# Transformer layer with three attention kinds, gated FFN and embedding gate

A Trainium2 kernel in Tile, and a series of changes to it. Each change is traced through the code, then its result is given.

The kernel splits the fp32 operands of its projections into a high and a low float32r part and forms each of these products on PE with three matmuls into PSUM banks from `gpsum` and `mpsum`, four slots each. `run_groups` walks a flat list of `Group`, `Product` and `Half` steps. Each `tick()` advances every background generator in `bg` by one yield, and so writes loads, splits, transposes and stores in between the matmuls. Activations share 69 `pages` slots, weights pass through `raw`, `wh` and `wl`, and intermediate results go to DRAM tiles such as `hdd`, `hd2` and `ppd`. Tile supplies the semaphores, while `tc.manual_schedule()` keeps each engine's program in the written order.

## The inputs

The reference program's inputs, by name, type and shape:

~~~text
x: float32 [1, 512, 2048]
p: float32 [1, 1, 512, 256]
attn_norm: float32 [1, 2048]
w_in: float32 [1, 2048, 6662]
fox_bf: float32 [1, 6]
lb_logits: float32 [1, 512]
hgrn_onorm: float32 [1, 128]
fox_qnorm: float32 [1, 128]
fox_knorm: float32 [1, 128]
moba_qnorm: float32 [1, 128]
moba_knorm: float32 [1, 128]
w_out: float32 [1, 2048, 2048]
ffn_norm: float32 [1, 2048]
w_gate: float32 [1, 2048, 5632]
w_up: float32 [1, 2048, 5632]
conv_w: float32 [1, 3, 5632]
conv_b: float32 [1, 5632]
w_down: float32 [1, 5632, 2048]
ple_norm: float32 [1, 2048]
w_ple_gate: float32 [1, 2048, 2048]
w_ple_proj: float32 [1, 256, 2048]
~~~

## The kernel

This version passes the check below. Parts that the changes do not touch are left out, as marked.

~~~python
import math
from contextlib import ExitStack
import concourse.bass as bass
import concourse.tile as tile
from concourse import mybir
from concourse._compat import with_exitstack
from concourse.masks import make_identity
F32 = mybir.dt.float32
F32R = mybir.dt.float32r
I32 = mybir.dt.int32
AF = mybir.ActivationFunctionType
ALU = mybir.AluOpType
AX = mybir.AxisListType
P = 128
T = 512
NT = T // P
D = 2048
KT = D // P
NB = 512
A_H, B_H, C_H = 4, 6, 6
D_FF = 5632
NJ = D_FF // NB
PLE = 256
EPS = 1e-6
TINY = 1e-30
NEG = -1e30
QSCALE = 128 ** -0.5
AQ, AFC, AI, AG = 0, 512, 1024, 1536
BQ, BK, BV, BF_ = 2048, 2816, 3584, 4352
CQ, CK, CV = 4358, 5126, 5894
CHUNK = 1056
class Group:
    def __init__(self, form, w, rows, cols, act, kts, evac, need=None, kpg=4, kpc=2, kgs=None, banks="gggg"):
        self.form, self.w, self.rows, self.cols, self.act = form, w, rows, cols, act
        self.n = sum(n for _, n in cols)
        self.evac = evac
        self.need = need
        self.kgs = kgs or [kts[i : i + kpg] for i in range(0, len(kts), kpg)]
        self.kpc = kpc
        self.banks = banks
        self.ps = None
# ... lines 42 to 48 left out
):
    nc = tc.nc
    PE, ACT, DVE, POOL, SP = nc.tensor, nc.scalar, nc.vector, nc.gpsimd, nc.sync
# ... lines 52 to 54 left out
    wpool = ctx.enter_context(tc.tile_pool(name="wpool", bufs=4))
    pages = ctx.enter_context(tc.tile_pool(name="pages", bufs=69))
    cpool = ctx.enter_context(tc.tile_pool(name="cpool", bufs=1))
    spool = ctx.enter_context(tc.tile_pool(name="spool", bufs=40))
    dpool = ctx.enter_context(tc.tile_pool(name="dpool", bufs=1, space=bass.MemoryType.DRAM))
    gpsum = ctx.enter_context(tc.tile_pool(name="gpsum", bufs=4, space=bass.MemoryType.PSUM))
    mpsum = ctx.enter_context(tc.tile_pool(name="mpsum", bufs=4, space=bass.MemoryType.PSUM))
    bctx = ExitStack()
    bpool = bctx.enter_context(tc.tile_pool(name="bpool", bufs=1))
    ctx.enter_context(tc.manual_schedule())
    xp_ = {}
    def open_xpool():
        bctx.close()
        xp_["p"] = ctx.enter_context(tc.tile_pool(name="xpool", bufs=2, reuse_waits="tile"))
    def xtile(tag):
        return xp_["p"].tile([P, 1024], F32, tag=tag, name=name(tag))
    uid = [0]
    def name(s):
        uid[0] += 1
        return f"{s}_{uid[0]}"
    def page(s="pg", dt=F32):
        return pages.tile([P, NB], dt, tag="pg", name=name(s))
    def small(s="sm"):
        return spool.tile([P, 16], F32, tag="sm", name=name(s))
    def const(shape, s, dt=F32):
        return cpool.tile(shape, dt, tag=s, name=s)
    def mbank():
        return mpsum.tile([P, NB], F32, tag="m", name=name("m"))
# ... lines 83 to 89 left out
    def rsqrt(y, a, n):
        t = small("nt")
        POOL.tensor_tensor(y[:, :n], a[:, :n], neghalf[:, :n], op=ALU.pow)
        POOL.tensor_tensor(t[:, :n], y[:, :n], y[:, :n], op=ALU.mult)
        POOL.tensor_tensor(t[:, :n], t[:, :n], a[:, :n], op=ALU.mult)
        POOL.tensor_scalar(t[:, :n], t[:, :n], -0.5, 1.5, op0=ALU.mult, op1=ALU.add)
        POOL.tensor_tensor(y[:, :n], y[:, :n], t[:, :n], op=ALU.mult)
# ... lines 97 to 99 left out
    def tick():
        for g in list(bg):
            try:
                next(g)
            except StopIteration:
                bg.remove(g)
    def after(gen):
        def g():
            yield
            yield from gen
        bg.append(g())
    def drain(*gens):
        for g in gens:
            while g in bg:
                try:
                    next(g)
                except StopIteration:
                    bg.remove(g)
    chunks = []
    wstate = {"dma": 0, "split": 0, "pre": 0, "raws": 0}
    def raw_tile():
        wstate["raws"] += 1
        return wpool.tile([P, CHUNK], F32, tag="raw", name=name("raw"), bufs=3)
    def split_into(c, src, m):
        h = wpool.tile([P, CHUNK], F32R, tag="wh", name=name("wh"), bufs=4)
        l = wpool.tile([P, CHUNK], F32R, tag="wl", name=name("wl"), bufs=4)
        c.h_, c.l_ = h[:, :m], l[:, :m]
        ACT.copy(c.h_, src)
        DVE.tensor_tensor(c.l_, src, c.h_.bitcast(F32), op=ALU.subtract)
    class Chunk:
        raw_need = 1
        look = 3
        early = False
        def clear(self):
            return True
        def __init__(self, g, kts):
            self.g, self.kts, self.nk = g, kts, len(kts)
# ... lines 137 to 148 left out
        def pre(self):
            pass
        def split(self):
            m = self.nk * self.g.n
            split_into(self, self.raw[:, :m], m)
            self.raw = None
            wstate["raws"] -= 1
    class Pair:
        def __init__(self, w, ct, done):
            self.w, self.ct, self.done = w, ct, done
        def block(self, t, r, c):
            n0 = (self.ct + c) * P
            v = self.w.rearrange("(m r p) n -> r p m n", r=2, p=P)[r]
            SP.dma_start(t[:, :1024].rearrange("p (m n) -> p m n", m=8), v[:, :, n0 : n0 + P])
    OPERAND = dict(P1="A11", P2="A12", P3="S4", P4="A22", P5="S1", P6="S2", P7="S3")
    class Product:
        look = 4
        early = True
        def clear(self):
            return True
        def __init__(self, pair, kind):
            self.pair, self.kind = pair, kind
            self.raw_need = 1 if kind in ("P1", "P5", "P2") else 0
# ... lines 172 to 201 left out
        def split(self):
            p_ = self.pair
            src = dict(
                P1=lambda: p_.b11, P2=lambda: p_.b21, P3=lambda: p_.b22, P4=lambda: p_.t2, P5=lambda: p_.t1,
                P6=lambda: p_.t2, P7=lambda: p_.t3,
            )[self.kind]()
            split_into(self, src[:, :1024], 1024)
    class Half:
        look = 4
        def __init__(self, c, kind, h, after):
            self.c, self.kind, self.h, self.after = c, kind, h, after
            self.raw_need = 1 if kind in ("P5", "P2") else 0
            self.early = (c.c, kind, h) != (0, "P5", 1)
            self.ready = False
        def clear(self):
            return self.after is None or self.after.ready
        def block(self, t, r, s):
            n0 = self.c.c * NB + s * 256
            v = self.c.w.rearrange("(m r p) n -> r p m n", r=2, p=P)[r][:, 4 * self.h : 4 * self.h + 4, n0 : n0 + 256]
            SP.dma_start(t[:, :1024].rearrange("p (m n) -> p m n", m=4), v)
# ... lines 222 to 246 left out
        def split(self):
            g, h = self.c, self.h
            src = dict(P2=g.b21, P7=g.b12, P3=g.b22).get(self.kind, g.b1)[h]
            split_into(self, src[:, :1024], 1024)
            self.ready = True
            if self.kind == "P7":
                wstate["raws"] -= 1
    class Columns:
        def __init__(self, w, c):
            self.w, self.c = w, c
            self.b1, self.b12, self.b21, self.b22 = ([None] * 2 for _ in range(4))
            self.s = {}
            self.res = {}
    def advance_dma(upto, must=False):
        while wstate["dma"] < min(upto, len(chunks)):
            c = chunks[wstate["dma"]]
            if wstate["raws"] + c.raw_need > 3 or not c.clear():
                assert not must
                return
            c.dma()
            wstate["dma"] += 1
# ... lines 268 to 279 left out
    def run_group(g, i, kts, cs, nxt):
# ... lines 281 to 287 left out
        for b in range(nb):
            if b < len(nxt):
                advance_split(nxt[b].i + 1)
            if i == 0:
                g.ps[b] = gpsum.tile([P, NB], F32, tag="g", name=name("g")) if g.banks[b] == "g" else mbank()
# ... lines 293 to 321 left out
    def run_product(c, ks):
        p_, kind = c.pair, c.kind
        if c.need:
            c.need(ks)
        advance_split(products[0, "P1"].i + 4 if ks[-1] < 7 else c.i + 3)
        m = T // 2
        if ks[0] > 0:
            pass
        elif kind == "P1":
            p_.x = gpsum.tile([P, NB], F32, tag="g", name=name("x"))
        elif kind == "P2":
            p_.y = mbank()
        elif kind == "P5":
            p_.z = mbank()
        ps = dict(P1="x", P6="x", P7="x", P4="x", P2="y", P5="z", P3="z")[kind]
        ps = getattr(p_, ps)[:, :m]
        st = kind in ("P1", "P2", "P5")
        vh = c.h_.rearrange("p (k n) -> p k n", k=8)
        vl = c.l_.rearrange("p (k n) -> p k n", k=8)
        for k in ks:
            ah, al = sop[OPERAND[kind], k]
            PE.matmul(ps, vh[:, k, :], ah, start=st and k == 0, stop=False, skip_group_check=not st)
            PE.matmul(ps, vh[:, k, :], al, start=False, stop=False, skip_group_check=not st)
            PE.matmul(ps, vl[:, k, :], ah, start=False, stop=k == 7, skip_group_check=not st)
            if k == 3:
                tick()
        while later:
            later.pop(0)()
        if ks[-1] == 7:
            later.append(lambda: evac_product(p_, kind))
        tick()
    def evac_product(p_, kind):
# ... lines 354 to 361 left out
        elif kind == "P2":
            p_.u = [page("pu") for _ in range(2)]
            DVE.tensor_tensor(p_.u[0][:, :m], p_.y[:, :m], p_.s1, op=ALU.add)
        elif kind == "P7":
            ACT.copy(p_.s1, x)
            DVE.tensor_tensor(p_.u[1][:, m:], p_.z[:, :m], p_.s1, op=ALU.add)
        elif kind == "P4":
            ACT.copy(p_.u[0][:, m:], x)
        elif kind == "P3":
            DVE.tensor_tensor(p_.u[1][:, :m], p_.z[:, :m], p_.s2, op=ALU.add)
            p_.done(p_)
    def run_half(c):
# ... lines 374 to 376 left out
        advance_split(c.i + 3)
        if kind == "P7" and h == 0 and g.c == 0:
            while later:
                later.pop(0)()
        if h == 0 and kind == "P1":
            g.x = gpsum.tile([P, NB], F32, tag="g", name=name("x"))
        elif h == 0 and kind == "P2":
            g.y = mbank()
        elif h == 0 and kind == "P5":
            g.z = mbank()
        ps = getattr(g, dict(P1="x", P6="x", P7="x", P4="x", P2="y", P5="z", P3="z")[kind])
        st = kind in ("P1", "P2", "P5")
        vh = c.h_.rearrange("p (k n) -> p k n", k=4)
        vl = c.l_.rearrange("p (k n) -> p k n", k=4)
        end = (g.c, kind, h) == (3, "P4", 1)
        for k, t in [(k, t) for t in range(2) for k in range(4)] if end else [(k, t) for k in range(4) for t in range(2)]:
            ah, al = eop[OPERAND[kind], 4 * h + k]
            o, a = ps[:, t * 256 : t * 256 + 256], slice(t * P, t * P + P)
            f = st and h == 0 and k == 0 and t == 0
            skip = t == 1 or not st
            PE.matmul(o, ah[:, a], vh[:, k, :], start=f, stop=False, skip_group_check=skip)
            PE.matmul(o, ah[:, a], vl[:, k, :], start=False, stop=False, skip_group_check=skip)
            PE.matmul(o, al[:, a], vh[:, k, :], start=False, stop=h == 1 and k == 3, skip_group_check=skip)
            if (k, t) == (1, 1):
                tick()
            if end and k == 3:
                while later:
                    later.pop(0)()
                for _ in finish_ple(g, page("pu"), 1, 0, g.x, [t]):
                    pass
        if end:
            return
        while later:
            later.pop(0)()
        if h == 1:
            later.append(lambda: evac_half(g, kind))
        tick()
    def evac_half(g, kind):
        if kind in ("P1", "P6", "P7"):
            g.s[kind] = page("ps")
            ACT.copy(g.s[kind], g.x)
        if kind in ("P2", "P7", "P3"):
            q, a, th, s = dict(P2=(g.__dict__.get("y"), "P1", 0, 0), P7=(g.z, "P7", 1, 1), P3=(g.z, "P6", 0, 1))[kind]
            u = page("pu")
            DVE.tensor_tensor(u, q, g.s[a], op=ALU.add)
            after(finish_ple(g, u, th, s, u, [0, 1]))
        elif kind == "P4":
            bg.append(finish_ple(g, page("pu"), 1, 0, g.x, [0, 1]))
    eop = {}
    sop = {}
    products = {}
    def run_groups(on_start=None):
        flat = []
        for g in groups:
            if isinstance(g, Half):
                flat.append((g, 0, None, [g]))
                continue
            if isinstance(g, tuple):
                c, ks = g
                if ks[0] == 0:
                    c.i = len(chunks)
                    chunks.append(c)
                flat.append((c, 0, ks, [c]))
                continue
            for i, kts in enumerate(g.kgs):
                cs = []
                for a in range(0, len(kts), g.kpc):
                    c = Chunk(g, kts[a : a + g.kpc])
                    c.i = len(chunks)
                    chunks.append(c)
                    cs.append(c)
                flat.append((g, i, kts, cs))
        chunks[:] = []
        for g, i, kts, cs in flat:
            for c in cs:
                if c not in chunks[-8:]:
                    c.i = len(chunks)
                    chunks.append(c)
        on_start()
        for n, (g, i, kts, cs) in enumerate(flat):
            nxt = flat[n + 1][3] if n + 1 < len(flat) else []
            if isinstance(g, Group) and nxt and not isinstance(nxt[0], Chunk):
                nxt = [f[3][0] for f in flat[n + 1 : n + 4]]
            if isinstance(g, Product):
                run_product(g, kts)
            elif isinstance(g, Half):
                run_half(g)
            else:
                run_group(g, i, kts, cs, nxt)
        while later:
            later.pop(0)()
        while bg:
            tick()
    def rows_to_columns(parts, t):
# ... lines 471 to 484 left out
    def rows(ap, r):
        return ap.rearrange("o (r c) -> (o r) c", c=P) if r > 1 else ap
    xp = [[None] * 4 for _ in range(4)]
    xk = [None] * 4
    def load_xk(kt):
        xk[kt] = page("x").rearrange("p (t c) -> p t c", t=4)
        SP.dma_start(xk[kt], x[:, kt * P : kt * P + P].rearrange("(t p) c -> p t c", p=P))
    def load_x(c):
        for t in range(NT):
            xp[t][c] = page("x")
            SP.dma_start(xp[t][c], x[t * P : t * P + P, c * NB : c * NB + NB])
    g_attn = const([P, KT], "g_attn")
    gains = const([P, 41], "gains")
    def load_g_attn():
        load_xk(0)
        raw = page("ga")
        DVE.memset(raw[:, :P], 0.0)
        ACT.dma_start(raw[:KT, :P], rows(attn_norm, KT))
        ACT.activation(warm, neghalf[:, 0:1], AF.Copy)
        ps = mbank()
        PE.transpose(ps[:, :P], raw[:, :P], ident)
        DVE.tensor_copy(g_attn, ps[:, :KT])
    def load_gains():
        yield
        yield from rows_to_columns(
            [
                (rows(ffn_norm, KT), KT), (rows(ple_norm, KT), KT), (rows(lb_logits, A_H), A_H), (hgrn_onorm, 1),
# ... lines 512 to 517 left out
        yield
    g_ffn, g_ple, lbl = gains[:, 0:KT], gains[:, KT : 2 * KT], gains[:, 32:36]
    g_on, g_fq, g_fk, g_mq, g_mk = (gains[:, 36 + i : 37 + i] for i in range(5))
    state = {}
    class Act:
# ... lines 523 to 531 left out
        def get(self, kt):
            return self.h[kt], self.l[kt]
        def turn(self, kt, src):
            c, o = kt // 4, (kt % 4) * P
            ps = mbank()
            for t in range(NT):
                s = src[t][c][:, o : o + P] if c or src is not xp else xk[kt][:, t, :]
                PE.transpose(ps[:, t * P : t * P + P], s, ident)
            self.h[kt], self.l[kt] = page("ah", F32R), page("al", F32R)
            gk = self.gain[:, kt : kt + 1]
            ACT.activation(self.h[kt], ps, AF.Copy, scale=gk)
# ... lines 543 to 546 left out
        def stat(self, t, c, src):
            junk = page("junk")
            ACT.activation(junk, src[t][c], AF.Square, accum_out=self.ss[:, t, 3 + c : 4 + c])
        def finish(self):
            a = small("a")
            DVE.tensor_reduce(a[:, :4], self.ss, axis=AX.X, op=ALU.add)
            POOL.tensor_scalar(a[:, :4], a[:, :4], 1.0 / D, EPS, op0=ALU.mult, op1=ALU.add)
            rsqrt(self.rstd, a, 4)
            self.stats = 1
        def broadcast(self):
            dg = page("dg")
            for t in range(NT):
                DVE.tensor_scalar(dg[:, t * P : t * P + P], ident, self.rstd[:, t : t + 1], None, op0=ALU.mult)
            for _ in range(2 if self is aT else 6):
                yield
            ps = mbank()
            for t in range(NT):
                PE.matmul(ps[:, t * P : t * P + P], ones, dg[:, t * P : t * P + P], start=True, stop=True)
            self.rb = page("rb") if self is aT else const([P, NB], "rb")
            yield
            DVE.tensor_copy(self.rb, ps)
        def stat_gen(self, src, c):
            for t in range(NT):
                self.stat(t, c, src)
                yield
        def turn_gen(self, src, c):
            yield
            for k in range(4):
                self.turn(4 * c + k, src)
                yield
        def finish_gen(self, rb):
            self.finish()
            yield
            if rb:
                yield from self.broadcast()
                yield
    aT, cT, eT = Act(g_attn), Act(g_ffn), Act(g_ple)
    def need_turned(act):
        def need(kts):
            while act.done <= kts[-1]:
                assert bg
                tick()
        return need
    lb, oml = const([P, A_H], "lb"), const([P, A_H], "oml")
    def lower_bounds():
# ... lines 592 to 598 left out
        DVE.tensor_tensor(lb, e[:, :n], e[:, :n], op=ALU.subtract)
        DVE.tensor_scalar(oml, lb, -1.0, 1.0, op0=ALU.mult, op1=ALU.add)
    a_q, a_f, a_k, a_v, a_g = ([None] * 4 for _ in range(5))
    mix = [None] * KT
    mixh, mixl = [None] * KT, [None] * KT
    lvl = {}
    def level_masks():
        for h in (1, 2, 4, 8, 16, 32, 64):
# ... lines 607 to 619 left out
            if key == 0:
                state["mi"] = pages.tile([P, NB], I32, tag="pg", name=name("mi"))
# ... lines 622 to 625 left out
    def evac_ai(b, ps):
        a_v[b] = page("av")
        ACT.activation(a_v[b], ps, AF.Copy, scale=aT.rstd[:, b : b + 1])
    def evac_aq(b, ps):
        a_q[b] = page("aq")
        DVE.tensor_tensor(a_q[b], ps, aT.rb, op=ALU.mult)
        ACT.activation(a_q[b], a_q[b], AF.Silu)
# ... lines 633 to 644 left out
    def evac_ag(b, ps):
        a_g[b] = page("ag")
        ACT.activation(a_g[b], ps, AF.Silu, scale=aT.rstd[:, b : b + 1])
# ... lines 648 to 758 left out
    def fox_constants():
        fox["bf"] = const([P, B_H], "bf")
        SP.dma_start(fox["bf"], fox_bf.to_broadcast([P, B_H]))
        fox["z"] = const([P, 4, B_H], "foxz")
        yield
    def fox_gates():
# ... lines 765 to 790 left out
        fox["d"] = dpool.tile([B_H, T], F32, tag="fd", name="fd")
# ... lines 792 to 800 left out
    def moba_constants():
        di, dm = pages.tile([P, NB], I32, tag="pg", name="di"), page("dm")
# ... lines 803 to 809 left out
    def evac_qk(u, key):
        def evac(b, ps):
            t = page("nat")
            ACT.copy(t, ps)
            u.setdefault(key, [None] * 4)[b] = t
            if b == 3:
                g = prep(u, key)
                u["prep" + key] = g
                bg.append(g)
        return evac
    def evac_v(u, lo, n, gates=False, last=True):
        def evac(b, ps):
            v = u.setdefault("v", [None] * 4)
# ... lines 823 to 891 left out
    def attention(u):
# ... lines 893 to 908 left out
        def split(h):
            parts[h] = []
            for t in (u["qT"][h], u["kT"][h]):
                th, tl = page("th", F32R), page("tl", F32R)
                ACT.copy(th, t)
                DVE.tensor_tensor(tl, t, th.bitcast(F32), op=ALU.subtract)
                parts[h] += [th, tl]
# ... lines 916 to 970 left out
        def normalise(n):
            h, i = tiles[n]
            b, s = Pt[n][:, : (i + 1) * P], sums.pop(n)
            DVE.reciprocal(s[:, 2:3], s[:, 1:2])
            DVE.tensor_scalar(b, b, s[:, 2:3], None, op0=ALU.mult)
        def turn(n):
            h, i = tiles[n]
            Tp[n] = mbank()
            for j in range(i + 1):
                PE.transpose(Tp[n][:, j * P : j * P + P], Pt[n][:, j * P : j * P + P], ident)
            Pt[n] = None
        def turned(n):
            h, i = tiles[n]
            if i == 0:
                pts[h] = [bpool.tile([P, 4, T], F32R, tag=s, name=name(s)) for s in ("pth", "ptl")]
            ph, pl = (t[:, : i + 1, i * P : i * P + P] for t in pts[h])
            src = Tp.pop(n)[:, : (i + 1) * P].rearrange("p (j t) -> p j t", t=P)
            ACT.copy(ph, src)
            DVE.tensor_tensor(pl, src, ph.bitcast(F32), op=ALU.subtract)
# ... lines 990 to 1040 left out
    def split_mix(kts):
        for kt in kts:
            mixh[kt], mixl[kt] = page("mh", F32R), page("ml", F32R)
            ACT.copy(mixh[kt], mix[kt])
            DVE.tensor_tensor(mixl[kt], mix[kt], mixh[kt].bitcast(F32), op=ALU.subtract)
            mix[kt] = None
            yield
    hp = [[None] * 4 for _ in range(4)]
    def load_h(c):
        for t in range(NT):
            hp[t][c] = page("h")
            SP.dma_start(hp[t][c], x[t * P : t * P + P, c * NB : c * NB + NB])
            yield
    def evac_o1(c):
        def evac(b, ps):
            DVE.tensor_tensor(hp[b][c], ps, hp[b][c], op=ALU.add)
        return evac
# ... lines 1058 to 1072 left out
    def operands_all():
        for kps in ((0, 1), (2, 3), (4, 5), (6,), (7,)):
            while kps[-1] not in ready:
                yield
            yield from operands(kps, g_ffn, sop)
            state["operands"] = kps[-1]
    def stats_store(c):
        while state["operands"] < 2 * c + 1:
            yield
        for t in range(NT):
            cT.stat(t, c, hp)
            hd[t, c] = dpool.tile([P, NB], F32, tag=name("hd"), name=name("hd"))
            SP.dma_start(hd[t, c], hp[t][c])
            yield
        if c == 3:
            yield from cT.finish_gen(True)
            state["rb"] = 1
    def operands(kps, gain, dst):
        m, n = T // 2, len(kps)
        scarce = n == 1 and kps[0] == 6 and dst is sop
        if n > 1:
            at = [xtile("T").rearrange("p (i t) -> p i t", i=2) for _ in range(2)]
        elif scarce:
            t = xtile("T").rearrange("p (r i t) -> p r i t", r=2, i=1)
            at = [t[:, r, :, :] for r in range(2)]
        else:
            at = [page("at").rearrange("p (i t) -> p i t", i=1) for _ in range(2)]
        for k in range(2 * n):
            kt = 2 * kps[0] + k
            c, o = kt // 4, kt % 4 * P
            ps = mbank()
            for t in range(NT):
                PE.transpose(ps[:, t * P : t * P + P], hp[t][c][:, o : o + P], ident)
            ACT.activation(at[k % 2][:, k // 2, :], ps, AF.Copy, scale=gain[:, kt : kt + 1])
            if k % 2 and n > 1:
                yield
        (a11, a21), (a12, a22) = [(t[:, :, :m], t[:, :, m:]) for t in at]
        while scarce and "mixed" not in state:
            yield
        temps = []
# ... lines 1113 to 1115 left out
        def temp(a, b, op):
            t = temps.pop() if temps else page("st").rearrange("p (i t) -> p i t", i=2)[:, :n, :]
            DVE.tensor_tensor(t, a, b, op=op)
            return t
        def whole(s, key):
            key = s, key, kps[0] // 2, id(dst)
            if key not in spages:
                spages[key] = page(s, F32R).rearrange("p (i t) -> p i t", i=2)
            i = kps[0] % 2
            return spages[key][:, i : i + n, :]
        def high(key, src):
            h = whole("sh", key)
            ACT.copy(h, src)
            return key, src, h
        def low(key, src, h):
            l = whole("sl", key)
            DVE.tensor_tensor(l, src, h.bitcast(F32), op=ALU.subtract)
            for i in range(n):
                dst[key, kps[i]] = h[:, i, :], l[:, i, :]
        p1 = high("A11", a11)
        s1 = temp(a21, a22, ALU.add)
        p5 = high("S1", s1)
        low(*p1)
        s2 = temp(s1, a11, ALU.subtract)
        p2 = high("A12", a12)
        low(*p5)
        low(*p2)
        yield
        p6 = high("S2", s2)
        s3 = temp(a11, a21, ALU.subtract)
        p7 = high("S3", s3)
        low(*p6)
        s4 = temp(a12, s2, ALU.subtract)
        low(*p7)
        p4 = high("A22", a22)
        p3 = high("S4", s4)
        low(*p4)
        low(*p3)
        yield
    def need_operands(kind):
        def need(ks):
            while (OPERAND[kind], ks[-1]) not in sop:
                tick()
        return need
    def stats_then(act, c, rb):
        yield from act.stat_gen(hp, c)
        if c == 3:
            yield from act.finish_gen(rb)
    conv = {}
    gg = {}
    hid = {}
    def conv_constants():
        r = lambda ap: ap.rearrange("o (r c) -> (o r) c", c=P)
        n = D_FF // P
        conv["w01"], conv["w2b"] = const([P, 2 * n], "cw01"), const([P, 2 * n], "cw2b")
        yield from rows_to_columns([(r(conv_w[0][0:1]), n), (r(conv_w[0][1:2]), n)], conv["w01"])
        yield
        yield from rows_to_columns([(r(conv_w[0][2:3]), n), (r(conv_b), n)], conv["w2b"])
        yield
    def conv_col(k, ct):
        n = D_FF // P
        if k < 2:
            return conv["w01"][:, k * n + ct : k * n + ct + 1]
        return conv["w2b"][:, (k - 2) * n + ct : (k - 2) * n + ct + 1]
    NC = D_FF // P
    cur = {}
    gates = {}
    hdd = {}
    steps = []
    def gate_done(p_):
        for i in range(2):
            gates[p_.ct + i] = p_.u[i]
            steps.append(lambda ct=p_.ct + i: gate_norm(ct))
            steps.append(lambda ct=p_.ct + i: gate_conv(ct))
    def up_done(p_):
        for i in range(2):
            steps.append(lambda ct=p_.ct + i, u=p_.u[i]: hidden(ct, u))
    zs = {}
    def gate_norm(ct):
        zs[ct] = page("z")
        g = gates[ct]
        DVE.tensor_tensor(zs[ct], g, cT.rb, op=ALU.mult)
        ACT.activation(g, zs[ct], AF.Identity, scale=conv_col(2, ct), bias=conv_col(3, ct))
    def gate_conv(ct):
        g, z = gates[ct], zs.pop(ct)
        DVE.scalar_tensor_tensor(
            g[:, 1:], z[:, : T - 1], conv_col(1, ct), g[:, 1:], op0=ALU.mult, op1=ALU.add
        )
        DVE.scalar_tensor_tensor(
            g[:, 2:], z[:, : T - 2], conv_col(0, ct), g[:, 2:], op0=ALU.mult, op1=ALU.add
        )
        ACT.activation(g, g, AF.Gelu_apprx_tanh)
    def hidden(ct, u):
        DVE.tensor_tensor(u, gates.pop(ct), u, op=ALU.mult)
        hdd[ct] = dpool.tile([P, T], F32, tag=name("hid"), name=name("hid"))
        def store():
            yield
            SP.dma_start(hdd[ct], u)
            state["stored"] = ct
        after(store())
    def step_all():
        while "rb" not in state:
            yield
        while "down" not in state or steps:
            if steps:
                steps.pop(0)()
            for _ in range(1 if "down" in state else 4):
                yield
    def hid_split(kt):
        u = page("hid")
        SP.dma_start(u, hdd[kt])
        for _ in range(4):
            yield
        hh, hl = page("hh", F32R), page("hl", F32R)
        ACT.copy(hh, u)
        yield
        DVE.tensor_tensor(hl, u, hh.bitcast(F32), op=ALU.subtract)
        hid[kt] = hh, hl
    def split_all(wide):
        for kt in range(NC):
            while kt > cur["kt"] + (5 if wide else 9) or kt not in hdd:
                yield
            bg.append(hid_split(kt))
            for _ in range(3 if wide else kt % 2):
                yield
    def load_h2(cs):
        for c in cs:
            for t in range(NT):
                hp[t][c] = page("h")
                SP.dma_start(hp[t][c], hd[t, c])
                yield
    def need_hidden(kts):
        while kts[-1] not in hid:
            assert bg
            tick()
        cur["kt"] = kts[-1]
    hd2 = {}
    state["e"] = -1
    def e_store(c):
        while state["e"] < c:
            yield
        yield from eT.stat_gen(hp, c)
        for t in range(NT):
            hd2[t, c] = dpool.tile([P, NB], F32, tag=name("hd"), name=name("hd"))
            SP.dma_start(hd2[t, c], hp[t][c])
        if c == 3:
            yield from eT.finish_gen(False)
            state["rstd"] = 1
    def evac_down(cs):
        def evac(b, ps):
            c, t = cs[b // 4], b % 4
            DVE.scalar_tensor_tensor(
                hp[t][c], ps, cT.rstd[:, t : t + 1], hp[t][c], op0=ALU.mult, op1=ALU.add
            )
            if t == 3:
                bg.append(e_store(c))
                turns.append(c)
                if c == 1:
                    bg.append(turn_all())
        return evac
    turns = []
    def turn_all():
        for c in range(4):
            while c not in turns:
                yield
            for kps in [(2 * c, 2 * c + 1)] if c < 3 else [(6,), (7,)]:
                yield from operands(kps, g_ple, eop)
            state["e"] = c
    ph, pl = [None] * 2, [None] * 2
    pp = {}
    def load_p():
        pt = xtile("b22").rearrange("p (k n) -> p k n", k=2)
        pt = [pt[:, k, :] for k in range(2)]
        for t in range(NT):
            SP.dma_start(pt[t // 2][:, (t % 2) * PLE : (t % 2) * PLE + PLE], p[t * P : t * P + P, :])
        for _ in range(6):
            yield
        for k in range(2):
            ps = mbank()
            for t in range(NT):
                o = (t % 2) * PLE + k * P
                PE.transpose(ps[:, t * P : t * P + P], pt[t // 2][:, o : o + P], ident)
            ph[k], pl[k] = page("ph", F32R), page("pl", F32R)
            ACT.copy(ph[k], ps)
            DVE.tensor_tensor(pl[k], ps, ph[k].bitcast(F32), op=ALU.subtract)
            yield
    ppd = {}
    def evac_pp(c):
        def evac(b, ps):
            t = page("ppe")
            if b % 2 == 0:
                ACT.copy(t, ps)
            else:
                DVE.tensor_copy(t, ps)
            ppd[b, c] = dpool.tile([P, NB], F32, tag=name("ppd"), name=name("ppd"))
            SP.dma_start(ppd[b, c], t)
        return evac
    def load_ple(g, th, s):
        r = []
        for src in (ppd, hd2):
            v = page("pp").rearrange("p (i n) -> p i n", i=2)
            for i in range(2):
                SP.dma_start(v[:, i, :], src[2 * th + i, g.c][:, s * 256 : s * 256 + 256])
            r.append(v)
        g.res[th, s] = r
    def finish_ple(g, u, th, s, src, tiles):
        while "rstd" not in state:
            yield
        q, h = g.res[th, s]
        u, src = (v.rearrange("p (i n) -> p i n", i=2) for v in (u, src))
        for i in tiles:
            b = 2 * th + i
            ACT.activation(u[:, i, :], src[:, i, :], AF.Sigmoid, scale=eT.rstd[:, b : b + 1])
        yield
        v = slice(tiles[0], tiles[-1] + 1)
        DVE.tensor_tensor(u[:, v, :], u[:, v, :], q[:, v, :], op=ALU.mult)
        DVE.tensor_tensor(u[:, v, :], u[:, v, :], h[:, v, :], op=ALU.add)
        yield
        for i in tiles:
            b, n0 = 2 * th + i, g.c * NB + s * 256
            SP.dma_start(out[b * P : b * P + P, n0 : n0 + 256], u[:, i, :])
    allk = list(range(KT))
    krow = lambda kt: kt * P
    need_a = need_turned(aT)
    def once(fn):
        done = []
        def need(kts):
            if not done:
                done.append(1)
                fn()
        return need
# ... lines 1347 to 1350 left out
    def evac_ag_last(b, ps):
        evac_ag(b, ps)
        if b == 3:
            state["ag"] = 1
    groups.append(Group(2, w_in, krow, [(AG, NB)], aT.get, allk, evac_ag_last))
    for n, u in enumerate(units):
# ... lines 1357 to 1369 left out
        else:
            groups.append(
                Group(2, w_in, krow, columns(heads, BV, CV), aT.get, allk, evac_v(u, 0, NB), need=vneed if n == 2 else None)
            )
    units[1]["split"] = units[2]["split"] = True
    mk = lambda kt: (mixh[kt], mixl[kt])
    order1 = [0, 1, 2, 3, 8, 9, 10, 11, 4, 5, 6, 7]
    order2 = [4, 5, 6, 7, 12, 13, 14, 15]
    for c in range(4):
        def need(kts, c=c):
            if c == 0 and kts[0] == 0:
                drain(units[0]["attn"])
                bg.append(split_mix([8, 9, 10, 11]))
                bg.append(load_h(0))
            if c == 0 and kts[0] == 4:
                drain(units[1]["attn"])
            while c == 0 and mixh[kts[-1]] is None:
                tick()
            if c < 3 and kts[0] == 8:
                bg.append(load_h(c + 1))
        o = order1 if c == 0 else order1[:8]
        groups.append(Group(2, w_out, krow, [(c * NB, NB)], mk, o, evac_o1(c), need=need))
    for c, lo, n in ((0, 0, NB), (1, 0, NB), (2, 0, NB), (3, 0, NB // 2), (3, NB // 2, NB // 2)):
        def need(kts, c=c, lo=lo):
            if c == 0:
                drain(units[2]["attn"])
                open_xpool()
                bg.append(conv_constants())
            elif lo and kts[0] == 12:
                state["mixed"] = 1
        o = order2[4:] if c == 0 else order2
        groups.append(
            Group(2, w_out, krow, [(c * NB + lo, n)], mk, o, evac_o2(c, lo, n), need=need, kpc=2 if n == NB else 4)
        )
    pairs = []
    for q in range(NC // 2):
        pairs.append(Pair(w_gate, 2 * q, gate_done))
        pairs.append(Pair(w_up, 2 * q, up_done))
    order = [(0, k, range(7)) for k in ("P1", "P5", "P2")] + [(0, k, [7]) for k in ("P1", "P5")]
    order += [(0, "P6"), (0, "P2", [7]), (0, "P7"), (1, "P1"), (0, "P4"), (0, "P3")]
    for r in range(1, len(pairs)):
        if r < len(pairs) - 1:
            order += [(r, "P5"), (r, "P6"), (r, "P2"), (r, "P7"), (r + 1, "P1"), (r, "P4"), (r, "P3")]
        else:
            for kind in ("P5", "P6", "P2", "P7"):
                order.insert(-1, (r, kind))
            order += [(r, "P4"), (r, "P3")]
    for r, kind, *ks in order:
        if (r, kind) not in products:
            c = products[r, kind] = Product(pairs[r], kind)
            c.need = None
            if r == 0:
                c.need = need_operands(kind)
            if (r, kind) == (1, "P1"):
                c.need = lambda ks: bg.append(step_all())
            if (r, kind) == (len(pairs) - 1, "P7"):
                def begin_down(ks):
                    cur["kt"] = -1
                    bg.append(split_all(True))
                c.need = begin_down
        groups.append((products[r, kind], list(ks[0]) if ks else list(range(8))))
    def again():
        cur["kt"] = -1
        hid.clear()
        bg.append(split_all(False))
    def proj(c, banks, ahead):
        def need(kts):
            if ahead:
                again()
            while pl[1] is None:
                tick()
        return Group(
            2, w_ple_proj, krow, [(c * NB, NB)], lambda kt: (ph[kt], pl[kt]), [0, 1], evac_pp(c), need=need, banks=banks
        )
    for cs in ((0, 1), (2,), (3,)):
        def need(kts, cs=cs):
            if kts[0] == 0:
                state["down"] = 1
                if cs[0] == 2:
                    again()
            if cs[0] == 2 and kts[0] == 4:
                bg.append(load_p())
            if NC - 8 < kts[0] <= NC - 4 and kts[0] % 4 == 0:
                bg.append(load_h2(cs))
            need_hidden(kts)
        two = len(cs) > 1
        if cs[0] == 3:
            groups.append(proj(0, "mmmm", True))
        groups.append(
            Group(2, w_down, krow, [(cs[0] * NB, len(cs) * NB)], hid.__getitem__, list(range(NC)), evac_down(cs),
                  need=need, kpg=2 if two else 4, kpc=1 if two else 2, banks="mmmmgggg" if two else "gggg")
        )
    for c in (1, 2, 3):
        groups.append(proj(c, "gggg", False))
    cols = [Columns(w_ple_gate, c) for c in range(4)]
    order = [(0, "P1", 0), (0, "P2", 0), (0, "P5", 0), (0, "P1", 1), (0, "P5", 1), (0, "P6", 0), (0, "P6", 1)]
    order += [(0, "P7", 0), (0, "P7", 1), (0, "P2", 1)]
    for c in range(4):
        if c:
            order += [(c, k, h) for k, h in (
                ("P5", 0), ("P5", 1), ("P6", 0), ("P6", 1), ("P2", 0), ("P7", 0), ("P7", 1), ("P2", 1)
            )]
        if c == 3:
            order += [(c, "P3", 0), (c, "P3", 1), (c, "P4", 0), (c, "P4", 1)]
        else:
            order += [(c, "P4", 0), (c, "P4", 1), (c, "P3", 0), (c, "P3", 1)]
            order[-2:-2] = [(c + 1, "P1", 0), (c + 1, "P1", 1)]
    halves = {}
    when = {("P6", 1): (1, 1), ("P7", 0): (0, 0), ("P4", 0): (1, 0), ("P3", 0): (0, 1)}
    for c, kind, h in order:
        last = dict(P1=(c - 1, "P4", h), P3=(c, "P7", h), P6=(c - 1, "P3", h)).get(kind)
        k = halves[c, kind, h] = Half(cols[c], kind, h, halves.get(last))
        def need(h, c=c, kind=kind):
            while (OPERAND[kind], 4 * h + 3) not in eop:
                tick()
            if (kind, h) in when:
                load_ple(cols[c], *when[kind, h])
        k.need = need
        groups.append(k)
    def start():
        load_g_attn()
# ... lines 1491 to 1496 left out
        advance_split(1)
        aT.turn(0, xp)
        def stat_k(kt):
            sq = page("sq")
            ACT.activation(sq, xk[kt].rearrange("p t c -> p (t c)"), AF.Square)
            DVE.tensor_reduce(aT.ss[:, :, kt], sq.rearrange("p (t c) -> p t c", t=4), axis=AX.X, op=ALU.add)
        plan = {}
        def at(n, fn, *args):
            plan.setdefault(n, []).append((fn, args))
        for i in (1, 2, 3):
            at(4 * i - 3, aT.turn, i, xp)
            at(4 * i - 3, load_x, i)
        for i in range(4):
            at(12 + 2 * i, aT.turn, 4 + i, xp)
            at(13 + 2 * i, stat_k, i)
        for i in range(8):
            at(20 + i, aT.turn, 8 + i, xp)
        for i, n in enumerate((20, 21, 22, 23, 24, 24, 25, 25, 26, 26, 27, 27)):
            at(n, aT.stat, i % 4, 1 + i // 4, xp)
        def first_steps():
            for n in range(28):
                for fn, args in plan.get(n, ()):
                    fn(*args)
                yield
            yield from aT.finish_gen(True)
            yield from level_masks()
# ... lines 1523 to 1525 left out
_INS = ['x', 'p', 'attn_norm', 'w_in', 'fox_bf', 'lb_logits', 'hgrn_onorm', 'fox_qnorm', 'fox_knorm',
        'moba_qnorm', 'moba_knorm', 'w_out', 'ffn_norm', 'w_gate', 'w_up', 'conv_w', 'conv_b', 'w_down',
        'ple_norm', 'w_ple_gate', 'w_ple_proj']
_OUTS = [((1, 512, 2048), 'float32')]
def kernel(**inputs):
# ... lines 1531 to 1537 left out
    for name in _INS:
        a = _np.ascontiguousarray(inputs[name])
        arrays[f"in_{name}_dram"] = a
        args.append(nc.dram_tensor(f"in_{name}_dram", a.shape, _mybir.dt.from_np(a.dtype), kind="ExternalInput").ap())
    for i, (shape, dtype) in enumerate(_OUTS):
        dt = _mybir.dt.from_np(_np.dtype(dtype))
        args.append(nc.dram_tensor(f"out_{i}_dram", shape, dt, kind="ExternalOutput").ap())
# ... lines 1545 to 1550 left out
~~~

## The check

Each version is built for the chip and then run in the instruction-level simulator with its race detector on. The run must end, and the outputs must be finite and agree with the reference within bounds. A version can fail by a data race (a PSUM bank conflict among them), a semaphore race, a deadlock, NaN or inf, wrong values, a read of memory that it has not written, or a refusal by the build. The simulator fills memory that was never written with NaN and refuses most reads of bytes that still belong to an earlier tile. Tile gives a tile its slot at its first write; tiles of one tag take their slots in the order in which the code first writes them, while other ready work may be reordered; a deadlock over slots is found when the kernel is built.

## Change 1, to the kernel above

~~~diff
--- before.py
+++ after.py
@@ -1445,9 +1445,7 @@
         def need(kts, cs=cs):
             if kts[0] == 0:
                 state["down"] = 1
-                if cs[0] == 2:
-                    again()
-            if cs[0] == 2 and kts[0] == 4:
+            if cs[0] == 0 and kts[0] == 20:
                 bg.append(load_p())
             if NC - 8 < kts[0] <= NC - 4 and kts[0] % 4 == 0:
                 bg.append(load_h2(cs))
~~~

This change drops the `again()` call at the start of the column-2 `w_down` group and moves the `load_p()` launch to `kts[0] == 20` of the (0, 1) group. Two things are to be checked: whether every `hid` entry the column-2 group reads still has its page within the 69 slots, and whether `mbank()` in `load_p` can get an `mpsum` slot at its new point in PE order.

`hid[kt]` names two pages, `hh` and `hl`, for each of 44 `kt`. Without this `again()` nothing clears `hid` between the (0, 1) pass and column 2, so `need_hidden` returns at once and column 2 reads the first pass's tiles. All 88 would have to live in 69 slots; `kt` 34 asks for the seventieth. That is a fault, but another stop comes before it.

`load_p` reaches `ps = mbank()` on its seventh tick. At its launch `cur["kt"]` is 19, so `split_all(True)` has launched at most `kt` 24. The 19 launches left, three yields apart, need over 50 ticks, so the transposes are written inside the group.

Its `banks="mmmmgggg"` holds all four `mpsum` slots until `evac_down` reads the sums over 44 `kt`. `tc.manual_schedule()` keeps PE's program in the written order, so the last of the group's matmuls stand behind `PE.transpose`, which waits for one of those slots. The circle is closed. At most 56 split pages are asked for by then, and later `ACT.copy(hh, u)` stand behind `ACT.copy(ph[k], ps)`.

Verdict: it deadlocks.

Result: the version deadlocked.

~~~text
DeadlockException: Deadlock detected!
Tile raw_2899_18769 (needed by I-18770, InstDMACopy from kernel.py::144) is waiting for a slot of tag 'raw' of pool 'wpool' (bufs=3); all of that tag's slots are held by raw_2873_18617, raw_2880_18674, raw_2886_18694.
Tile m_2891_18740 (needed by I-18741, InstMatmult from kernel.py::1297) is waiting for a slot of tag 'm' of pool 'mpsum' (bufs=4); all of that tag's slots are held by m_2742_17923, m_2748_17942, m_2751_17955, m_2754_17965.
If the tiles on a line above must be live at the same time, raise bufs= for their tag or give some of them another tag.
  line 1543, in kernel: with _tile.TileContext(nc) as tc:
~~~

## Change 2, to the kernel above

~~~diff
--- before.py
+++ after.py
@@ -1288,8 +1288,8 @@
         pt = [pt[:, k, :] for k in range(2)]
         for t in range(NT):
             SP.dma_start(pt[t // 2][:, (t % 2) * PLE : (t % 2) * PLE + PLE], p[t * P : t * P + P, :])
-        for _ in range(6):
-            yield
+        yield
+        yield
         for k in range(2):
             ps = mbank()
             for t in range(NT):
@@ -1428,14 +1428,12 @@
                     bg.append(split_all(True))
                 c.need = begin_down
         groups.append((products[r, kind], list(ks[0]) if ks else list(range(8))))
-    def again():
-        cur["kt"] = -1
-        hid.clear()
-        bg.append(split_all(False))
-    def proj(c, banks, ahead):
+    def proj(c, banks, again):
         def need(kts):
-            if ahead:
-                again()
+            if again:
+                cur["kt"] = -1
+                hid.clear()
+                bg.append(split_all(False))
             while pl[1] is None:
                 tick()
         return Group(
@@ -1445,16 +1443,14 @@
         def need(kts, cs=cs):
             if kts[0] == 0:
                 state["down"] = 1
-                if cs[0] == 2:
-                    again()
-            if cs[0] == 2 and kts[0] == 4:
+            if cs[0] == 0 and kts[0] == 20:
                 bg.append(load_p())
             if NC - 8 < kts[0] <= NC - 4 and kts[0] % 4 == 0:
                 bg.append(load_h2(cs))
             need_hidden(kts)
         two = len(cs) > 1
-        if cs[0] == 3:
-            groups.append(proj(0, "mmmm", True))
+        if not two:
+            groups.append(proj(cs[0] - 2, "mmmm", True))
         groups.append(
             Group(2, w_down, krow, [(cs[0] * NB, len(cs) * NB)], hid.__getitem__, list(range(NC)), evac_down(cs),
                   need=need, kpg=2 if two else 4, kpc=1 if two else 2, banks="mmmmgggg" if two else "gggg")
~~~

This change launches `load_p()` during the (0, 1) `w_down` group with fewer yields, and puts a restarting `proj` before each single-column `w_down` group. Two things are to be checked: whether `hid` is cleared and refilled only between the passes that read it, and whether the `mbank()` tiles in `load_p` can get `mpsum` slots while the `mmmmgggg` accumulators are open.

`hid.clear()` now runs only in the `need` of the `proj` before column 2 and of the one before column 3. By then the `w_down` group in front has passed `need_hidden` for `kt` 43, and `run_groups` has written its last step. `kt` 42 was launched before 43, so no `hid_split` adds an old entry after the clear. `split_all(False)` then refills `hid` for one pass. This place holds.

`load_p` is appended at `kts[0] == 20` of the (0, 1) group and, after its two yields, calls `mbank()` on its third tick. `cur["kt"]` is 19 at the launch, so `split_all(True)` still has `kt` 25 to 43 to launch, three yields apart. More than 50 ticks of the group remain.

Banks 0 to 3 of `"mmmmgggg"` fill `mpsum`, which has `bufs=4`. Each is freed only by the `DVE.scalar_tensor_tensor` in `evac_down`, which needs the matmuls of `kt` 42 and 43. On PE those stand behind the `PE.transpose` of `load_p`, and that transpose waits for a fifth `m` slot. Neither side can move, so the kernel deadlocks.

Verdict: it deadlocks.

Result: the version deadlocked.

~~~text
DeadlockException: Deadlock detected!
Tile m_2888_18711 (needed by I-18712, InstMatmult from kernel.py::1297) is waiting for a slot of tag 'm' of pool 'mpsum' (bufs=4); all of that tag's slots are held by m_2742_17923, m_2748_17942, m_2751_17955, m_2754_17965.
If the tiles on a line above must be live at the same time, raise bufs= for their tag or give some of them another tag.
  line 1541, in kernel: with _tile.TileContext(nc) as tc:
~~~

## Change 3, to the kernel above

This one passes the check and is taken as given; a later change starts from it.

~~~diff
--- before.py
+++ after.py
@@ -446,6 +446,7 @@
                     chunks.append(c)
                     cs.append(c)
                 flat.append((g, i, kts, cs))
+        splice(flat)
         chunks[:] = []
         for g, i, kts, cs in flat:
             for c in cs:
@@ -455,8 +456,8 @@
         on_start()
         for n, (g, i, kts, cs) in enumerate(flat):
             nxt = flat[n + 1][3] if n + 1 < len(flat) else []
-            if isinstance(g, Group) and nxt and not isinstance(nxt[0], Chunk):
-                nxt = [f[3][0] for f in flat[n + 1 : n + 4]]
+            if isinstance(g, Group) and (g.w is w_ple_proj or nxt and (nxt[0].early or nxt[0].look > 3 or nxt[0].g.w is w_ple_proj)):
+                nxt = [c for f in flat[n + 1 : n + 4] for c in f[3]][: 4 - len(cs)]
             if isinstance(g, Product):
                 run_product(g, kts)
             elif isinstance(g, Half):
@@ -1132,13 +1133,16 @@
             DVE.tensor_tensor(l, src, h.bitcast(F32), op=ALU.subtract)
             for i in range(n):
                 dst[key, kps[i]] = h[:, i, :], l[:, i, :]
+        pause = [None] * (dst is eop)
         p1 = high("A11", a11)
         s1 = temp(a21, a22, ALU.add)
         p5 = high("S1", s1)
         low(*p1)
+        yield from pause
         s2 = temp(s1, a11, ALU.subtract)
         p2 = high("A12", a12)
         low(*p5)
+        yield from pause
         low(*p2)
         yield
         p6 = high("S2", s2)
@@ -1163,7 +1167,7 @@
             yield from act.finish_gen(rb)
     conv = {}
     gg = {}
-    hid = {}
+    hids = [{}, {}, {}]
     def conv_constants():
         r = lambda ap: ap.rearrange("o (r c) -> (o r) c", c=P)
         n = D_FF // P
@@ -1178,7 +1182,7 @@
             return conv["w01"][:, k * n + ct : k * n + ct + 1]
         return conv["w2b"][:, (k - 2) * n + ct : (k - 2) * n + ct + 1]
     NC = D_FF // P
-    cur = {}
+    curs = [-6] * 3
     gates = {}
     hdd = {}
     steps = []
@@ -1221,7 +1225,7 @@
                 steps.pop(0)()
             for _ in range(1 if "down" in state else 4):
                 yield
-    def hid_split(kt):
+    def hid_split(n, kt):
         u = page("hid")
         SP.dma_start(u, hdd[kt])
         for _ in range(4):
@@ -1230,13 +1234,13 @@
         ACT.copy(hh, u)
         yield
         DVE.tensor_tensor(hl, u, hh.bitcast(F32), op=ALU.subtract)
-        hid[kt] = hh, hl
-    def split_all(wide):
+        hids[n][kt] = hh, hl
+    def split_all(n):
         for kt in range(NC):
-            while kt > cur["kt"] + (5 if wide else 9) or kt not in hdd:
-                yield
-            bg.append(hid_split(kt))
-            for _ in range(3 if wide else kt % 2):
+            while kt > curs[n] + (9 if n else 5) or kt not in hdd:
+                yield
+            bg.append(hid_split(n, kt))
+            for _ in range(kt % 2 if n else 3):
                 yield
     def load_h2(cs):
         for c in cs:
@@ -1244,15 +1248,18 @@
                 hp[t][c] = page("h")
                 SP.dma_start(hp[t][c], hd[t, c])
                 yield
-    def need_hidden(kts):
-        while kts[-1] not in hid:
+    def need_hidden(n, kts):
+        curs[n] = max(curs[n], -1)
+        while kts[-1] not in hids[n]:
             assert bg
             tick()
-        cur["kt"] = kts[-1]
+        curs[n] = kts[-1]
     hd2 = {}
     state["e"] = -1
     def e_store(c):
         while state["e"] < c:
+            yield
+        for _ in range(12 if c == 3 else 0):
             yield
         yield from eT.stat_gen(hp, c)
         for t in range(NT):
@@ -1278,8 +1285,12 @@
         for c in range(4):
             while c not in turns:
                 yield
+            for _ in range(12 if c < 3 else 0):
+                yield
             for kps in [(2 * c, 2 * c + 1)] if c < 3 else [(6,), (7,)]:
-                yield from operands(kps, g_ple, eop)
+                for step in operands(kps, g_ple, eop):
+                    for _ in range(2 if c < 3 else 1):
+                        yield
             state["e"] = c
     ph, pl = [None] * 2, [None] * 2
     pp = {}
@@ -1424,43 +1435,41 @@
                 c.need = lambda ks: bg.append(step_all())
             if (r, kind) == (len(pairs) - 1, "P7"):
                 def begin_down(ks):
-                    cur["kt"] = -1
-                    bg.append(split_all(True))
+                    curs[0] = -1
+                    bg.append(split_all(0))
                 c.need = begin_down
         groups.append((products[r, kind], list(ks[0]) if ks else list(range(8))))
-    def again():
-        cur["kt"] = -1
-        hid.clear()
-        bg.append(split_all(False))
-    def proj(c, banks, ahead):
+    def proj(c, banks):
         def need(kts):
-            if ahead:
-                again()
             while pl[1] is None:
                 tick()
         return Group(
             2, w_ple_proj, krow, [(c * NB, NB)], lambda kt: (ph[kt], pl[kt]), [0, 1], evac_pp(c), need=need, banks=banks
         )
-    for cs in ((0, 1), (2,), (3,)):
-        def need(kts, cs=cs):
+    for n, cs in enumerate(((0, 1), (2,), (3,))):
+        def need(kts, n=n, cs=cs):
             if kts[0] == 0:
                 state["down"] = 1
-                if cs[0] == 2:
-                    again()
             if cs[0] == 2 and kts[0] == 4:
                 bg.append(load_p())
-            if NC - 8 < kts[0] <= NC - 4 and kts[0] % 4 == 0:
+            if kts[0] == (24 if n else NC - 4):
                 bg.append(load_h2(cs))
-            need_hidden(kts)
+            if n < 2 and kts[0] == NC - 4 * (n + 1):
+                bg.append(split_all(n + 1))
+            need_hidden(n, kts)
         two = len(cs) > 1
-        if cs[0] == 3:
-            groups.append(proj(0, "mmmm", True))
         groups.append(
-            Group(2, w_down, krow, [(cs[0] * NB, len(cs) * NB)], hid.__getitem__, list(range(NC)), evac_down(cs),
+            Group(2, w_down, krow, [(cs[0] * NB, len(cs) * NB)], hids[n].__getitem__, list(range(NC)), evac_down(cs),
                   need=need, kpg=2 if two else 4, kpc=1 if two else 2, banks="mmmmgggg" if two else "gggg")
         )
-    for c in (1, 2, 3):
-        groups.append(proj(c, "gggg", False))
+    final = groups[-1]
+    for c in (2, 3):
+        groups.append(proj(c, "gggg"))
+    def splice(flat):
+        at = [n for n, (g, i, kts, cs) in enumerate(flat) if g is final]
+        for c, n in ((1, at[7]), (0, at[3])):
+            g = proj(c, "mmmm")
+            flat.insert(n, (g, 0, [0, 1], [Chunk(g, [0, 1])]))
     cols = [Columns(w_ple_gate, c) for c in range(4)]
     order = [(0, "P1", 0), (0, "P2", 0), (0, "P5", 0), (0, "P1", 1), (0, "P5", 1), (0, "P6", 0), (0, "P6", 1)]
     order += [(0, "P7", 0), (0, "P7", 1), (0, "P2", 1)]
~~~

## Change 4, on top of change 3

This one passes the check and is taken as given; later changes start from it.

~~~diff
--- before.py
+++ after.py
@@ -446,7 +446,6 @@
                     chunks.append(c)
                     cs.append(c)
                 flat.append((g, i, kts, cs))
-        splice(flat)
         chunks[:] = []
         for g, i, kts, cs in flat:
             for c in cs:
@@ -1149,9 +1148,11 @@
         s3 = temp(a11, a21, ALU.subtract)
         p7 = high("S3", s3)
         low(*p6)
+        yield from pause
         s4 = temp(a12, s2, ALU.subtract)
         low(*p7)
         p4 = high("A22", a22)
+        yield from pause
         p3 = high("S4", s4)
         low(*p4)
         low(*p3)
@@ -1458,18 +1459,14 @@
                 bg.append(split_all(n + 1))
             need_hidden(n, kts)
         two = len(cs) > 1
+        if cs[0] == 3:
+            groups.append(proj(0, "mmmm"))
         groups.append(
             Group(2, w_down, krow, [(cs[0] * NB, len(cs) * NB)], hids[n].__getitem__, list(range(NC)), evac_down(cs),
                   need=need, kpg=2 if two else 4, kpc=1 if two else 2, banks="mmmmgggg" if two else "gggg")
         )
-    final = groups[-1]
-    for c in (2, 3):
+    for c in (1, 2, 3):
         groups.append(proj(c, "gggg"))
-    def splice(flat):
-        at = [n for n, (g, i, kts, cs) in enumerate(flat) if g is final]
-        for c, n in ((1, at[7]), (0, at[3])):
-            g = proj(c, "mmmm")
-            flat.insert(n, (g, 0, [0, 1], [Chunk(g, [0, 1])]))
     cols = [Columns(w_ple_gate, c) for c in range(4)]
     order = [(0, "P1", 0), (0, "P2", 0), (0, "P5", 0), (0, "P1", 1), (0, "P5", 1), (0, "P6", 0), (0, "P6", 1)]
     order += [(0, "P7", 0), (0, "P7", 1), (0, "P2", 1)]
~~~

## Change 5, on top of change 4

~~~diff
--- before.py
+++ after.py
@@ -388,24 +388,17 @@
         st = kind in ("P1", "P2", "P5")
         vh = c.h_.rearrange("p (k n) -> p k n", k=4)
         vl = c.l_.rearrange("p (k n) -> p k n", k=4)
-        end = (g.c, kind, h) == (3, "P4", 1)
-        for k, t in [(k, t) for t in range(2) for k in range(4)] if end else [(k, t) for k in range(4) for t in range(2)]:
+        for k in range(4):
             ah, al = eop[OPERAND[kind], 4 * h + k]
-            o, a = ps[:, t * 256 : t * 256 + 256], slice(t * P, t * P + P)
-            f = st and h == 0 and k == 0 and t == 0
-            skip = t == 1 or not st
-            PE.matmul(o, ah[:, a], vh[:, k, :], start=f, stop=False, skip_group_check=skip)
-            PE.matmul(o, ah[:, a], vl[:, k, :], start=False, stop=False, skip_group_check=skip)
-            PE.matmul(o, al[:, a], vh[:, k, :], start=False, stop=h == 1 and k == 3, skip_group_check=skip)
-            if (k, t) == (1, 1):
+            for t in range(2):
+                o, a = ps[:, t * 256 : t * 256 + 256], slice(t * P, t * P + P)
+                f = st and h == 0 and k == 0 and t == 0
+                skip = t == 1 or not st
+                PE.matmul(o, ah[:, a], vh[:, k, :], start=f, stop=False, skip_group_check=skip)
+                PE.matmul(o, ah[:, a], vl[:, k, :], start=False, stop=False, skip_group_check=skip)
+                PE.matmul(o, al[:, a], vh[:, k, :], start=False, stop=h == 1 and k == 3, skip_group_check=skip)
+            if k == 1:
                 tick()
-            if end and k == 3:
-                while later:
-                    later.pop(0)()
-                for _ in finish_ple(g, page("pu"), 1, 0, g.x, [t]):
-                    pass
-        if end:
-            return
         while later:
             later.pop(0)()
         if h == 1:
@@ -418,6 +411,13 @@
         if kind in ("P2", "P7", "P3"):
             q, a, th, s = dict(P2=(g.__dict__.get("y"), "P1", 0, 0), P7=(g.z, "P7", 1, 1), P3=(g.z, "P6", 0, 1))[kind]
             u = page("pu")
+            if kind == "P3" and g.c == 3:
+                for i in range(2):
+                    v = slice(i * 256, i * 256 + 256)
+                    DVE.tensor_tensor(u[:, v], q[:, v], g.s[a][:, v], op=ALU.add)
+                    for _ in finish_ple(g, u, th, s, u, [i]):
+                        pass
+                return
             DVE.tensor_tensor(u, q, g.s[a], op=ALU.add)
             after(finish_ple(g, u, th, s, u, [0, 1]))
         elif kind == "P4":
~~~

This change removes the special tile-by-tile ending of the last `P4` half from `run_half` and makes `evac_half` finish column 3's `P3` synchronously, one 256-column half at a time. Two things are to be checked: whether `state["rstd"]` and `g.res[0, 1]` are set when the synchronous `finish_ple` runs, and whether column 3's `P4` result is still evacuated and stored before the kernel ends.

Column 3's `P3` evacuation is queued by half (3, "P3", 1) and popped from `later` in (3, "P4", 0). The `need` of (3, "P3", 0) calls `load_ple(cols[3], 0, 1)`, which sets `g.res[0, 1]`. The new `for _ in finish_ple(...)` loop calls no `tick()`, so `rstd` must already be set. Half (0, "P3", 1) waits for `("S4", 7)`, written by the last segment of `operands((7,), ...)`. The next tick sets `state["e"]` to 3. `e_store(3)` then spends 12 delay yields, 4 in `stat_gen` and 1 in `finish_gen`. Between that half and (3, "P4", 0) stand 38 halves of two ticks each, 76 ticks against about 18. The synchronous loop therefore finds `rstd` and ends.

Half (3, "P4", 1) now takes the common path: it accumulates into `g.x` without a start, appends `evac_half` to `later` and ticks. At the end `run_groups` pops `later`, which appends `finish_ple(g, page("pu"), 1, 0, g.x, [0, 1])`. `while bg:` then ticks it past both yields to the two output DMAs. `g.res[1, 0]` was loaded by the `need` of (3, "P4", 0).

Verdict: it passes the check.

Result: the version passed the check.
